# A change to a kernel

A Trainium2 kernel in raw Bass. Each change is traced through the code before it is run; then its result is given, and at the end why.

## The inputs

From the reference program:

~~~python
D_MODEL = 1024
BATCH = 1
SEQ = 512
DEPTH = 2
GRID_W = 64
CTX_LEN = 256
N_MIXERS = 3
CHUNK = 64
CONV_K = 3
Q_BLOCK = 128
ROPE_BASE = 10000.0
EPS = 1e-6
ADA_CHUNKS = 6
GDN_HEADS = 8
GDN_HEAD_K = 128
GDN_HEAD_V = 128
GDN_KW = GDN_HEADS * GDN_HEAD_K
GDN_VW = GDN_HEADS * GDN_HEAD_V
GDN_IN = 2 * GDN_KW + 2 * GDN_VW + 4 * GDN_HEADS
SSD_INNER = 2 * D_MODEL
SSD_HEAD_DIM = 64
SSD_HEADS = SSD_INNER // SSD_HEAD_DIM
SSD_GROUPS = 8
SSD_STATE = 128
SSD_GN = SSD_GROUPS * SSD_STATE
SSD_CONV_CH = SSD_INNER + 2 * SSD_GN
SSD_IN = SSD_INNER + SSD_CONV_CH + 2 * SSD_HEADS
MLA_HEADS = 16
MLA_NOPE = 64
MLA_ROPE = 32
MLA_V = 64
MLA_Q_RANK = 768
MLA_KV_RANK = 256
MLA_IN = MLA_Q_RANK + MLA_KV_RANK + MLA_ROPE
N_EXPERTS = 16
EXPERT_FF = 1024
EC_CAPACITY = 2
F32 = jnp.float32
FOX_HEADS = 8
FOX_HEAD_DIM = 64
FOX_WIDTH = FOX_HEADS * FOX_HEAD_DIM
POOL_WINDOWS = (2, 4, 8, 16)
POOL_GROUPS = len(POOL_WINDOWS)
POOL_WIDTH = D_MODEL - FOX_WIDTH
LRU_WIDTH = D_MODEL
def setup_inputs(seed=0):
    out = dict(first_inputs(seed))
    for name, value in second_inputs(seed + 1).items():
        if name != "x":
            out[name + "_2"] = value
    return out
def setup_inputs(seed=0):
    import zlib
    import numpy as np
    out = dict(_drawn_inputs(seed))
    spreads = {}
    factors = {'gdn_norm_g': 2.979,
     'ssd_conv_b': 3.357,
     'ssd_d': 3.058,
     'od_b_a_2': 58.953,
     'od_b_x_2': 25.003,
     'norm2_g': 2.932}
    for name, (base, spread) in spreads.items():
        noise = np.random.default_rng([zlib.crc32(name.encode()), seed]).standard_normal(out[name].shape)
        drawn = base * np.exp(spread * noise) if base else spread * noise
        out[name] = __import__('jax').numpy.asarray(drawn.astype(out[name].dtype))
    for name, factor in factors.items():
        out[name] = (out[name] * factor).astype(out[name].dtype)
    return out
~~~

## The kernel

This version passes the check below. Parts that the changes do not touch are left out, as marked.

~~~python
from contextlib import ExitStack, contextmanager
import numpy as np
import concourse.bass as bass
from concourse import mybir
F32 = mybir.dt.float32
U32 = mybir.dt.uint32
ALU = mybir.AluOpType
ACT = mybir.ActivationFunctionType
AX = mybir.AxisListType
P = 128
D = 1024
KT = D // P
# ... lines 13 to 15 left out
TC, TX = NC // P, NX // P
# ... lines 17 to 35 left out
class Marks:
    def __init__(self, sem, *names):
        self.sem, self.names = sem, names
    def skip_step(self, engine):
        engine.sem_inc(self.sem, len(self.names))
    def at(self, step, name):
        return step * len(self.names) + self.names.index(name) + 1
class StepMarks:
    def __init__(self, sem, steps):
        self.sem, self.steps = sem, steps
    def at(self, step, name):
        return sum(len(names) for names in self.steps[:step]) + self.steps[step].index(name) + 1
MOST_EXTRA = 6
class Ring:
# ... lines 50 to 56 left out
        self.slot, self.before, self.times, self.turn = [], [], [], []
        self.last, self.count, self.turns, self.next = {}, {}, {}, 0
    def plan(self, name, source, slot=None):
        n = len(self.loads)
        if slot is None:
# ... lines 62 to 64 left out
        self.loads.append(source if isinstance(source, tuple) else (source,))
# ... lines 66 to 77 left out
    def parts(self, n):
        slot, sources = self.slot[n], self.loads[n]
        if len(sources) == 1:
            return [self.part(slot, sources[0].shape)]
        _, a, b = sources[0].shape
        whole = self.place(slot)[:, 0:len(sources) * a * b].rearrange("p (a m b) -> p a m b", m=len(sources), b=b)
        return [whole[:, :, m, :] for m in range(len(sources))]
    def view(self, name):
        n = self.index[name]
        sources = self.loads[n]
        if len(sources) == 1:
            return self.parts(n)[0]
        _, a, b = sources[0].shape
        return self.place(self.slot[n])[:, 0:len(sources) * a * b].rearrange("p (a m b) -> p a m b", m=len(sources), b=b)
# ... lines 92 to 94 left out
    def claim(self, engine, name):
        n = self.index[name]
        engine.wait_ge(self.used[self.slot[n]], self.turn[self.before[n]])
    def done(self, engine, name):
        n = self.index[name]
        engine.wait_ge(self.used[self.slot[n]], self.turn[n])
    def used_up(self, name):
        return self.used[self.slot[self.index[name]]]
    def feed(self, sp, last):
        end = -1 if last is None else self.index[last]
        while self.issued < len(self.loads):
            n = self.issued
            before, slot = self.before[n], self.slot[n]
            if (before is not None and before > end) or slot - self.slots >= len(self.extra):
                break
            if before is not None:
                sp.wait_ge(self.used[slot], self.turn[before])
            for target, source in zip(self.parts(n) if self.loads[n] else (), self.loads[n]):
                sp.dma_start(target, source).then_inc(self.arrived[slot], 16)
            self.issued += 1
class Core:
# ... lines 116 to 119 left out
    def sb(self, ctx, name, *shape):
        self.buffers += 1
        return ctx.enter_context(self.nc.sbuf_tensor(f"{name}_b{self.buffers}", [P, *shape], F32))
    @contextmanager
    def stage(self, *names):
        self.stages += 1
        sems = [self.nc.alloc_semaphore(name=f"{n}_s{self.stages}") for n in names]
        with self.nc.Block() as block:
            yield (block, *sems)
        self.nc.clear_and_free_semaphores(sems)
        self.nc.all_engine_barrier()
# ... lines 131 to 137 left out
def place_constants(core):
    nc, ctx, dram = core.nc, core.ctx, core.dram
    core.ident = core.sb(ctx, "ident", P)
    core.ones = core.sb(ctx, "ones", P)
    core.tri = core.sb(ctx, "tri", 2, P)
    core.strict = core.sb(ctx, "strict", 2, P)
    core.level = core.sb(ctx, "level", len(LEVELS), P)
    core.iota = core.sb(ctx, "iota", 2 * CAPX)
    core.zero = core.sb(ctx, "zero", 1)
    core.eps = core.sb(ctx, "eps", 1)
    core.col0, at = {}, 0
    for name, _ in VECTORS:
        core.col0[name] = at
        at += int(np.prod(dram[name].shape)) // P
    core.cols = core.sb(ctx, "cols", at)
    width = {n: int(np.prod(dram[n].shape)) for n in HEADED}
    core.heads = core.sb(ctx, "heads", sum(width.values()))
    core.head, first = {}, 0
    for n in HEADED:
        core.head[n] = core.heads[:, first:first + width[n]]
        first += width[n]
    core.c2 = core.sb(ctx, "c2", KT, 2)
def constants(core, X):
    with core.stage("columns_loaded", "heads_loaded", "made") as (block, columns_loaded, heads_loaded, made):
# ... lines 162 to 169 left out
        def _(pool):
# ... lines 171 to 173 left out
            pool.memset(core.eps[:], EPS)
# ... lines 175 to 186 left out
            for n, s in enumerate(LEVELS):
# ... lines 188 to 192 left out
            for n, s in enumerate(LEVELS):
# ... lines 194 to 205 left out
        def _(act):
            act.wait_ge(columns_loaded, 16)
            for i, name in enumerate(("c", "c_ctx")):
# ... lines 209 to 211 left out
def columns(core, name, index=0, count=KT):
# ... lines 213 to 216 left out
def ada_multiply(core, pe, bank, name, lane=0, first=True, last=True):
# ... lines 218 to 224 left out
def ada_turn(core, pe, target, rows, tiles):
    for c in range(4):
        last = pe.matmul(target[:, c, :], rows[:, c * P:(c + 1) * P], core.ada_pick[:, 0:2 * tiles], start=True, stop=True)
# ... lines 228 to 241 left out
class Renorm:
# ... lines 243 to 245 left out
    def __init__(self, core, own, sems, groups, X, ready, bank, junk, xn=None, hT=None, factor=None, shift=None, M=None,
                 gain=None, residual=True, scalar_rows=(0,), free=None):
        names = (self.POST if M else ()) + (self.PRE if hT else ())
        self.sem = dict(zip(names, sems))
        self.core, self.groups, self.X, self.M, self.gain, self.residual = core, groups, X, M, gain, residual
        self.ready, self.bank, self.junk, self.xn, self.hT = ready, bank, junk, xn, hT
        self.factor, self.shift, self.scalar_rows, self.free = factor, shift, scalar_rows, free
        n = sum(len(g) for g in groups)
# ... lines 254 to 258 left out
    def first(self, g):
        return sum(len(x) for x in self.groups[:g])
    def numbers(self, g):
        return slice(self.first(g), self.first(g + 1))
    def rows(self, g):
        return [(q, self.first(g) + q, t) for q, t in enumerate(self.groups[g])]
    def on_scalar(self, g, q):
        return g * len(self.scalar_rows) + sum(x <= q for x in self.scalar_rows)
    def on_vector(self, g, q):
        return self.first(g) + q + 1 - self.on_scalar(g, q)
    def square(self, act, source, sums, n, sem):
        if self.junked:
            act.wait_ge(*self.junked)
        act.activation(self.junk, source, ACT.Square, accum_out=sums[:, n:n + 1]).then_inc(sem, 1)
# ... lines 273 to 277 left out
    def post_root(self, act, g):
        c = self.numbers(g)
        act.wait_ge(self.sem["post_mean"], g + 1)
        act.activation(self.post_rms[:, c], self.post_ss[:, c], ACT.Sqrt).then_inc(self.sem["post_rooted"], 1)
    def weigh(self, dve, rows):
        for q, n, t in rows:
            dve.wait_ge(self.sem["post_squared"], n + 1)
            dve.tensor_tensor(self.M(t), self.M(t), self.gain, ALU.mult).then_inc(self.sem["gained"], 1)
    def post_inverse(self, dve, g):
        c = self.numbers(g)
        if self.residual:
# ... lines 289 to 292 left out
        if self.residual:
# ... lines 294 to 296 left out
    def join(self, dve, g):
        dve.wait_ge(self.sem["post_inverse"], g + 1)
        for q, n, t in self.rows(g):
            if self.residual:
# ... lines 301 to 303 left out
            else:
                dve.scalar_tensor_tensor(out=self.M(t), in0=self.M(t), scalar=self.post_inv[:, n:n + 1], in1=self.gain,
                                         op0=ALU.mult, op1=ALU.mult).then_inc(self.sem["gained"], 1)
    def wait_joined(self, engine, g, q):
        if not self.M:
            self.ready(engine, g, q)
        else:
            engine.wait_ge(self.sem["joined" if self.residual else "gained"], self.first(g) + q + 1)
# ... lines 312 to 315 left out
    def pre_root(self, act, g):
        c = self.numbers(g)
        act.wait_ge(self.sem["mean"], g + 1)
        act.activation(self.rms[:, c], self.ss[:, c], ACT.Sqrt).then_inc(self.sem["rooted"], 1)
# ... lines 320 to 342 left out
    def wait_scaled(self, engine, g, q):
        if q in self.scalar_rows:
            engine.wait_ge(self.sem["scaled_on_scalar"], self.on_scalar(g, q))
        else:
            engine.wait_ge(self.sem["scaled_on_vector"], self.on_vector(g, q))
    def turn(self, pe, g, after=None):
        for q, n, t in self.rows(g):
            self.wait_scaled(pe, g, q)
            if after is not None:
# ... lines 352 to 359 left out
    def move_on_scalar(self, act, g):
        for q, n, t in self.rows(g):
            act.wait_ge(self.sem["turned"], 2 * n + 1)
            for k in range(4):
                source, target = self.bank(g, q, 0)[:, k * P:(k + 1) * P], self.hT(t)[:, k, :]
                f = self.factor(t)[:, k:k + 1]
                if self.shift:
                    last = act.activation(target, source, ACT.Identity, scale=f, bias=self.shift(t)[:, k:k + 1])
                else:
                    last = act.activation(target, source, ACT.Copy, scale=f)
# ... lines 370 to 383 left out
class TailNorm(Renorm):
# ... lines 385 to 387 left out
    def __init__(self, core, own, sems, groups, X, ready, bank, junk, M, gain, hT=None, factor=None):
        Renorm.__init__(self, core, own, (), groups, X, ready, bank, junk, hT=None, factor=factor, M=None, gain=gain)
        self.sem = dict(zip(self.POST + (self.PRE if hT else ()), sems))
        self.M, self.hT = M, hT
        n = sum(len(g) for g in groups)
# ... lines 393 to 398 left out
    def early_weigh(self, dve, g):
        c = self.numbers(g)
        for q, n, t in self.rows(g):
            dve.wait_ge(self.sem["early_squared"], n + 1)
            dve.tensor_tensor(self.M(t)[:, :self.HALF], self.M(t)[:, :self.HALF], self.gain[:, :self.HALF], ALU.mult) \
# ... lines 404 to 406 left out
    def square(self, act, source, sums, n, sem):
        if self.junked:
            act.wait_ge(*self.junked)
        act.activation(self.junk[:, :source.shape[-1]], source, ACT.Square, accum_out=sums[:, n:n + 1]).then_inc(sem, 1)
# ... lines 411 to 415 left out
    def weigh(self, dve, rows):
        for q, n, t in rows:
            dve.wait_ge(self.sem["post_squared"], n + 1)
            dve.tensor_tensor(self.M(t)[:, self.HALF:], self.M(t)[:, self.HALF:], self.gain[:, self.HALF:], ALU.mult) \
# ... lines 420 to 450 left out
def opening(core, own, X, last_load):
    mod = core.mods[0]
    hT = core.sb(own, "hT", KT, T)
    groups = [[t, t + 1] for t in range(0, TT, 2)]
    n_first = 4 * ADA_FIRST
    with ExitStack() as inner, core.stage("laid", "rows_moved", "rows_turned", "biased", "factored", *Renorm.PRE) as (
            block, laid, rows_moved, rows_turned, biased, factored, *sems):
# ... lines 458 to 461 left out
        def ready(engine, g, q):
            engine.wait_ge(core.input_loaded[g], 16 * len(groups[g]))
        steps = Renorm(core, inner, sems, groups, lambda t: X[:, t, :], ready,
# ... lines 465 to 477 left out
                if j == 1:
                    steps.turn(pe, 0)
            pe.wait_ge(rows_moved, 1)
            ada_turn(core, pe, ada_columns(by_column, ADA_FIRST), rows[:], ADA_FIRST).then_inc(rows_turned, 1)
            pe.wait_ge(biased, 1)
            steps.turn(pe, 1)
            steps.turn(pe, 2, 0)
        @block.scalar
        def _(act):
            steps.pre_square(act, 0)
            for g in range(len(groups)):
                steps.pre_root(act, g)
                if g + 1 < len(groups):
                    steps.pre_square(act, g + 1)
                steps.scale_on_scalar(act, g)
            act.wait_ge(factored, 1)
            for g in range(len(groups)):
                steps.move_on_scalar(act, g)
        @block.vector
        def _(dve):
            dve.memset(core.c32[:], 0.0).then_inc(laid, 1)
            dve.wait_ge(laid, 1)
            at = GROUP - 2
            dve.tensor_copy(core.c32[:, at:at + KT * GROUP].rearrange("p (k n) -> p k n", n=GROUP)[:, :, 0:2], core.c2[:]) \
                .then_inc(laid, 1)
            dve.tensor_reduce(core.ada_pick[:], core.ident[:].rearrange("p (q i) -> p i q", i=GROUP)[:, 0:2 * SIDES, :],
                              AX.X, ALU.add).then_inc(laid, 1)
            for g in range(len(groups)):
                steps.pre_inverse(dve, g)
                steps.scale_on_vector(dve, g)
            core.ring.done(dve, f"ada0_{ADA_FIRST - 1}")
            dve.tensor_copy(rows[:], products[:]).then_inc(rows_moved, 1)
            dve.wait_ge(rows_turned, 1)
            dve.tensor_tensor(mod[:, 0:n_first, :].rearrange("p (j c) i -> p j c i", c=4), ada_by_tile(by_column, ADA_FIRST),
                              ada_bias(core, 0, 0, n_first).rearrange("p (j c) i -> p j c i", c=4), ALU.add) \
                .then_inc(biased, 1)
            dve.wait_ge(biased, 1)
            ada_factor(core, dve, 0, 0).then_inc(factored, 1)
            dve.wait_ge(factored, 1)
            for g in range(len(groups)):
                steps.move_on_vector(dve, g)
    return hT
def norm_rows(core, X, groups, sources, hT, factor, shift, xn, last_load, gain_source=None):
    names = (Renorm.POST if gain_source is not None else ()) + Renorm.PRE
    G = len(groups)
    with ExitStack() as own, core.stage("gain_loaded", *[f"loaded{g}" for g in range(G)], *names) as (
            block, gain_loaded, *sems):
# ... lines 525 to 535 stand in the diff
                for target, source in sources(g):
                    sp.dma_start(target, source).then_inc(loaded[g], 16)
            if gain is not None:
                sp.dma_start(gain[:], gain_source.partition_broadcast(P)).then_inc(gain_loaded, 16)
            core.ring.feed(sp, last_load)
        @block.scalar
        def _(act):
            if gain is not None:
# ... lines 544 to 549 stand in the diff
                if g + 1 < G:
                    steps.pre_square(act, g + 1)
                steps.scale_on_scalar(act, g)
                if g:
                    steps.move_on_scalar(act, g - 1)
            steps.move_on_scalar(act, G - 1)
        @block.vector
        def _(dve):
            if gain is not None:
                dve.wait_ge(gain_loaded, 16)
                for g in range(G):
                    steps.post_inverse(dve, g)
                    steps.join(dve, g)
            for g in range(G):
                steps.pre_inverse(dve, g)
                steps.scale_on_vector(dve, g)
                if g:
                    steps.move_on_vector(dve, g - 1)
            steps.move_on_vector(dve, G - 1)
        @block.tensor
        def _(pe):
            for g in range(G):
                steps.turn(pe, g, g - 2 if g >= 2 else None)
CV = T + 2
HALF_T = T // 2
SEQ0 = NC + 2
def norm_twice(core, X, M, hT, factor, last_load, gain, inv):
    names = ("weighed", "squared", "squared_on_vector", "summed", "rooted", "inverted", "scaled_on_scalar",
             "scaled_on_vector", "turned", "moved_on_scalar", "moved_on_vector")
    with ExitStack() as own, core.stage(*names) as (
            block, weighed, squared, squared_on_vector, summed, rooted, inverted, scaled_on_scalar,
            scaled_on_vector, turned, moved_on_scalar, moved_on_vector):
        junk = core.sb(own, "squares", 2, D)
        ss, means, roots = (core.sb(own, name, 2, 2, 2) for name in ("sum_squares", "means", "roots"))
        G = TX // 2
        def bank(t, i):
            return core.bank[2 * t + i]
        @block.sync
        def _(sp):
            core.ring.feed(sp, last_load)
        @block.scalar
        def _(act):
            def square(n, source, target):
                if n:
                    act.wait_ge(squared, n)
                act.activation(junk[:, 0, :], source, ACT.Square, accum_out=target).then_inc(squared, 1)
            def root(g):
                act.wait_ge(summed, 3 * g + 3)
                act.activation(roots[:, g], means[:, g], ACT.Sqrt).then_inc(rooted, 1)
# ... lines 599 to 607 left out
            for g in range(G):
# ... lines 609 to 617 left out
        def _(dve):
            def weigh(t):
                dve.tensor_tensor(M[:, t, :], X[:, t, :], gain, ALU.mult).then_inc(weighed, 1)
# ... lines 621 to 646 left out
            for g in range(G):
# ... lines 648 to 671 left out
class ConvTable:
    def __init__(self, units, sides):
        self.units, self.slots, self.place, self.made = units, [], {}, []
        firsts = products = combined = 0
        for u, (_, _, _, kind, _) in enumerate(units):
# ... lines 677 to 683 left out
            for n, part in enumerate(parts):
# ... lines 685 to 713 left out
def conv_project(core, hT, units, taps, bias, last_load, token_blocks, S, side=(), complete=False, skip=None, chain=None, claim=None):
    nc = core.nc
    with ExitStack() as own, core.stage("product", "token_sums", "weight_sums", "first_copied", "combined", "padded",
# ... lines 717 to 732 left out
        U = core.sb(own, "conv_parts", 3, HALF_T)
        side_rows = core.sb(own, "side_rows", 512) if side else None
        side_layers = [(layer, [j for j, (x, _) in enumerate(side) if x == layer]) for layer in sorted({x for x, _ in side})]
        N = len(units)
# ... lines 737 to 745 left out
        def tiles_before(u, kind):
            return 2 * sum(k == kind for k in kinds[:u])
        def padded_at(u, tile):
            return 2 * sum(not table.seven(v) for v in range(u)) + tile + 1
# ... lines 750 to 762 left out
        def last_of_load(u):
            return u == N - 1 or units[u + 1][0] != units[u][0]
# ... lines 765 to 773 left out
        def _(pe):
            def wait_bank(u, part):
                before = table.before(u, part)
                if before is None:
# ... lines 778 to 831 left out
            def turn(u, tile):
# ... lines 833 to 837 left out
                for h, (a, b) in enumerate(turn_runs):
# ... lines 839 to 876 left out
            for u, (name, _, _, kind, _) in enumerate(units):
# ... lines 878 to 895 left out
                else:
# ... lines 897 to 901 left out
                    if decays and u == 1:
                        decays.sum(pe)
# ... lines 904 to 915 left out
            for place in range(3):
                posts(N - 1, place)
        @block.scalar
        def _(act):
# ... lines 920 to 930 left out
            def lay(u, tile):
# ... lines 932 to 938 left out
                else:
                    for h in range(2):
                        part = ("tile", tile, h)
                        act.wait_ge(product, table.product(u, part))
                        for target, a, b in halves_of(r, h == 0):
                            last = act.activation(target, acc(u, part, HALF_T)[:, a:b], ACT.Copy)
# ... lines 945 to 947 left out
            def silu(u, tile):
                _, _, ch, kind, target = units[u]
                cols = late_cols if kind == "late" else slice(0, CV)
                act.wait_ge(convolved, 3 * (2 * u + tile + 1))
                out = target[tile] if kind in ("plain", "late") else cv[:, tile, cols]
                act.activation(out, cv[:, tile, cols], ACT.Silu,
                               bias=bias(ch + tile) if bias else 0.0).then_inc(activated, 1)
            def root(u):
# ... lines 956 to 961 left out
                act.activation(rt, square_sums, ACT.Sqrt, bias=core.eps[:, 0:1]).then_inc(rooted, 1)
            act.wait_ge(blank, 1)
            for u in range(N):
# ... lines 965 to 992 left out
            silu(N - 1, 0)
            silu(N - 1, 1)
            root(N - 1)
        @block.vector
        def _(dve):
# ... lines 998 to 1018 left out
            def into_rows(u, name, tile, first_half, one, x):
                dve.wait_ge(convolved, 3 * (2 * (u - 1) + tile + 1))
                for target, a, b in halves_of(raw[:, tile, :], first_half):
                    last = dve.tensor_tensor(target, one[:, a:b], acc(u, ("product", x, 0), HALF_T)[:, a:b], ALU.add)
# ... lines 1023 to 1103 left out
            def store(u, tile):
# ... lines 1105 to 1107 left out
                for h, (a, b) in enumerate(turn_runs):
# ... lines 1109 to 1128 left out
            for u in range(1, N):
# ... lines 1130 to 1160 left out
            if table.seven(N - 1):
                make(N - 1, "c12")
            norm(N - 2)
            for tile in range(2):
                convolve(N - 1, tile)
            for tile in range(2):
                square(N - 1, tile)
            for tile in range(2):
                store(N - 1, tile)
            invert(N - 1)
            norm(N - 1)
# ... lines 1172 to 1184 left out
class Narrow:
    def __init__(self, core, own, n, tokens, banks):
        self.core, self.n = core, n
# ... lines 1188 to 1213 left out
    def copy(self, dve, multiplied, copied):
        for r, ((a, b), bank) in enumerate(zip(self.runs, self.banks)):
            dve.wait_ge(multiplied, r + 1)
            dve.tensor_copy(self.parts[:, a:b], bank[:, 0:b - a]).then_inc(copied, 1)
    def turn(self, pe, acc, copied):
        for r, (a, b) in enumerate(self.runs):
# ... lines 1220 to 1232 left out
class DecayChain:
# ... lines 1234 to 1237 left out
        self.core, self.load, self.H, self.n, self.bias, self.a_log, self.dec = core, load, H, n, bias, a_log, dec
# ... lines 1239 to 1247 left out
    def begin(self, sems):
        (self.laid, self.multiplied, self.copied, self.turned, self.on_vector, self.on_scalar, self.summed) = sems
# ... lines 1250 to 1257 left out
    def sum(self, pe):
        pe.wait_ge(self.on_vector, 5)
        for d in (FWD, BWD):
            pe.matmul(self.sums[:, :, d, :], self.core.tri[:, d, :], self.dec.g[:, :, d, :], start=True, stop=True)
        pe.matmul(self.wholes, self.core.ones[:], self.flat(self.dec.g), start=True, stop=True).then_inc(self.summed, 1)
# ... lines 1263 to 1315 left out
GQ = 4
def delta_scan(core, qT, kT, V, O, dec, h0, last_load):
# ... lines 1318 to 1335 left out
    with ExitStack() as own, core.stage("pe_f", "pe_b", "dve_f", "dve_b", "act_f", "act_b", "pool_f", "pool_b",
# ... lines 1337 to 1351 left out
        U = core.sb(own, "d_u", 2, GQ, P)
# ... lines 1353 to 1356 left out
        G = core.sb(own, "d_gap", 2, GQ, P)
# ... lines 1358 to 1388 left out
        def wait(engine, marks, s, name):
            engine.wait_ge(marks.sem, marks.at(s, name))
# ... lines 1391 to 1404 left out
        def _(pool):
            def attention(s):
                for d in (FWD, BWD):
# ... lines 1408 to 1410 left out
                    pool.tensor_tensor(AT[:, d], G[:, d], over_heads(core.tri[:, d, :]), ALU.mult) \
                        .then_inc(pom[d].sem, 1)
            for s in steps():
                for n, size in enumerate(SMALL):
# ... lines 1415 to 1430 left out
        def _(pe):
# ... lines 1432 to 1480 left out
            for s in steps():
# ... lines 1482 to 1512 left out
                for n, size in enumerate(LEVELS):
# ... lines 1514 to 1561 left out
        def _(act):
            for s in steps():
                for d in (FWD, BWD):
# ... lines 1565 to 1573 left out
                    for h in range(GQ):
                        last = act.activation(G[:, d, h, :], rows[:, h, :], ACT.Abs, scale=-1.0,
# ... lines 1576 to 1578 left out
                    act.activation(E[:, d], G[:, d], ACT.Exp, scale=-1.0).then_inc(acm[d].sem, 1)
# ... lines 1580 to 1613 left out
        def _(dve):
# ... lines 1615 to 1670 left out
            for s in steps():
                for d in (FWD, BWD):
                    wait(dve, pem[d], s, "qk")
                    dve.tensor_tensor(G[:, d], B[d][2], E[:, d], ALU.mult).then_inc(dvm[d].sem, 1)
# ... lines 1675 to 1735 left out
def gemm_seven(core, src, groups, tiles, evac, last_load, T, on_scalar=False, tail=None, heads=None, begun=(0, 0)):
# ... lines 1737 to 1741 left out
    loads = [(j, r, load, n // 2, sum(m for _, m in group[:r])) for j, group in enumerate(groups)
             for r, (load, n) in enumerate(group)]
    units = [(i, p) for i in range(len(loads)) for p in range(pairs)]
    u0 = len(units) - pairs
    with ExitStack() as own, core.stage("token_sums", "weight_sums", "plain", "product", "combined", "first_copied",
# ... lines 1747 to 1751 left out
        def rows_ready(engine, g, q):
            engine.wait_ge(moved, 2 * (u0 + g) + q + 1)
        def rows_ready_early(engine, u):
            engine.wait_ge(moved, 2 * u + 2)
# ... lines 1756 to 1759 left out
        joins = steps is not None and steps.M is not None
        renews = joins and steps.hT is not None
        turns = steps is not None and not joins
        halves = sum(n for n, _ in enumerate(loads) if loads[n][0] == 0 and loads[n + 1][0] == 1) * pairs
# ... lines 1764 to 1796 left out
        def _(pe):
            for u, (i, p) in enumerate(units):
# ... lines 1799 to 1804 left out
                if u == 0:
                    w = ring.view(load)
                    for side, tile in enumerate((p, p + pairs)):
# ... lines 1808 to 1857 left out
        def evacuate(engine, u, links):
            def linked(instruction):
                links[0] += 1
                instruction.then_inc(link, 1)
                engine.wait_ge(link, links[0])
# ... lines 1863 to 1865 left out
            for side, tile in enumerate((p, p + pairs)):
                if u == 0:
                    engine.wait_ge(plain, side + 1)
                if not on_scalar and 2 * u + side:
                    engine.wait_ge(moved, 2 * u + side)
                part = core.bank[side][:] if u == 0 else at[:, 2 * side:2 * side + 2, :].rearrange("p n c -> p (n c)")
                evac(engine, linked, j, r, tiles[tile], part).then_inc(moved, 1)
# ... lines 1873 to 1933 left out
        def _(dve):
# ... lines 1935 to 1989 left out
            for u, (i, p) in enumerate(units):
# ... lines 1991 to 2041 left out
class JoinTail:
    def __init__(self, core, own, X, M, gain_source, hT=None, factor=None, out=None, following=None):
        self.following = following
        self.core, self.X, self.M, self.gain_source, self.hT = core, X, M, gain_source, hT
        self.factor, self.out = factor, out
        self.gain = core.sb(own, "gain_row", D)
        self.junk = core.sb(own, "squares", D)
    def names(self):
        return ("gain_loaded", "rows_stored") + TailNorm.POST + (TailNorm.PRE if self.hT is not None else ())
    def steps(self, core, own, sems, groups, ready, bank):
        self.gain_loaded, self.rows_stored, *rest = sems
        hT = self.hT
        return TailNorm(core, own, rest, groups, lambda t: self.X[:, t, :], ready, bank, self.junk[:],
                        lambda t: self.M[:, t, :], self.gain[:],
                        (lambda t: hT[:, :, tile_cols(t)]) if hT is not None else None, lambda t: self.factor)
# ... lines 2057 to 2061 left out
    def load(self, sp):
        sp.dma_start(self.gain[:], self.gain_source.partition_broadcast(P)).then_inc(self.gain_loaded, 16)
    def wait_rows(self, dve):
        pass
    def wait_loaded(self, dve):
        dve.wait_ge(self.gain_loaded, 16)
    def store(self, sp, steps, g):
        if self.out is not None:
# ... lines 2070 to 2072 left out
    def end(self, sp, groups):
        if self.out is not None:
            sp.wait_ge(self.rows_stored, 16 * TX)
class RouteTail:
    def __init__(self, core, X, source, first, xn, hT, junk, keep=False):
        self.core, self.X, self.source, self.first, self.xn, self.hT, self.junk = core, X, source, first, xn, hT, junk
# ... lines 2079 to 2083 left out
    def steps(self, core, own, sems, groups, ready, bank):
        self.rows_loaded, self.normed_stored, *self.rows_stored = sems[:5]
        self.groups = groups
        def free(engine, g, q):
            if self.in_place(g):
                engine.wait_ge(self.rows_stored[g], 32)
        return Renorm(core, own, sems[5:], groups, self.row, ready, bank, self.junk,
# ... lines 2091 to 2096 left out
    def load(self, sp):
        for t in range(self.first, TT):
            sp.dma_start(self.row(t), self.source(t)).then_inc(self.rows_loaded, 16)
# ... lines 2100 to 2121 left out
class Heads:
# ... lines 2123 to 2125 left out
        self.core, self.y, self.yT, self.gate, self.streams, self.first = core, y, yT, gate, streams, first
# ... lines 2127 to 2129 left out
    def begin(self, own, sems, tiles, cols, moved, combined):
        (self.gate_spread, self.gate_copied, self.squared, self.mean, self.rooted, self.inverse, self.gated,
         self.turned, self.turned_on_scalar, self.turned_on_vector) = sems
# ... lines 2133 to 2156 left out
    def rows(self, v):
        return [(q, 2 * v + q, t - self.first) for q, t in enumerate(self.tiles[v])]
# ... lines 2159 to 2173 left out
class DeltaHeads(Heads):
# ... lines 2175 to 2188 left out
    def on_scalar(self, act, v):
        if v == 0:
            act.wait_ge(self.mean, 1)
            act.activation(self.rms[:], self.ss[:], ACT.Sqrt).then_inc(self.rooted, 1)
# ... lines 2193 to 2224 left out
class BlockHeads(Heads):
# ... lines 2226 to 2264 left out
    def end_scalar(self, act):
        act.wait_ge(self.mean, 2)
        act.activation(self.rms[:], self.rms[:], ACT.Sqrt).then_inc(self.rooted, 1)
# ... lines 2268 to 2288 left out
def add_parts(M):
    def evac(dve, linked, j, r, t, part):
        target = M[:, t, j * 512:(j + 1) * 512]
        if r == 0:
            return dve.tensor_copy(target, part)
        return dve.tensor_tensor(target, target, part, ALU.add)
    return evac
def swiglu_up(core, hT, hid, T, loads, last_load, following):
# ... lines 2297 to 2302 left out
    with ExitStack() as own, core.stage("plain", "token_sums", "weight_sums", "product", "combined", "activated", "stored",
# ... lines 2304 to 2319 left out
        def _(pe):
            for u, (name, _, _, c, _) in enumerate(units):
# ... lines 2322 to 2373 left out
        def _(dve):
# ... lines 2375 to 2385 left out
            def combine(u):
                name, part, f, _, last_of_load = units[u]
                at = C[:, u % 2]
                if part == "gate":
                    before = [n for n in range(u - 1) if units[n][1] == "gate" and n % 2 == u % 2]
                    if before:
                        dve.wait_ge(activated, sum(units[n][1] == "gate" for n in range(before[-1] + 1)))
                else:
                    before = [n for n in range(u - 1) if units[n][1] == "gate" and n % 2 == u % 2]
                    if before:
                        dve.wait_ge(activated, sum(units[n][1] == "gate" for n in range(before[-1] + 1)))
                    if u >= 2:
                        dve.wait_ge(stored, sum(units[n][1] == "up" for n in range(u - 1)))
# ... lines 2399 to 2413 left out
                if part == "up":
                    gates = sum(units[n][1] == "gate" and units[n][2] <= f for n in range(u))
# ... lines 2416 to 2433 left out
class EvenJobs:
    START = [("ev_v", t) for t in range(TX)] + [("ev_k", 0), ("ev_q", 0)]
    GROUPS = len(WINDOWS)
    def __init__(self, parts):
        self.jobs, self.at, self.pooled_at, self.scaled_at = list(self.START), {}, {}, {}
        last = self.GROUPS - 1
        for p in range(last):
            for n, load in enumerate(("ev_k", "ev_q", "ev_u")):
# ... lines 2442 to 2457 left out
    def plain(self, n):
        return sum(load != "mix" for load, _ in self.jobs[:n + 1])
    def number(self, load, c):
        return self.plain(self.jobs.index((load, c)))
def even_mix(core, hT, QT, KT_, U, V, uT, aT, last_load, late):
    pairs, parts, lead, groups = FH // 2, NX // FD, WINDOWS[-1], len(WINDOWS)
# ... lines 2464 to 2466 left out
    with ExitStack() as own, core.stage(
# ... lines 2468 to 2491 left out
        def target(load, c):
# ... lines 2493 to 2495 left out
        def _(sp):
# ... lines 2497 to 2502 left out
            for p in range(pairs):
                for r, h in enumerate(heads):
# ... lines 2505 to 2512 left out
        def _(pe):
# ... lines 2514 to 2562 left out
            def values(p):
# ... lines 2564 to 2566 left out
                for j in range(TX):
                    for r, h in enumerate(heads):
# ... lines 2569 to 2600 left out
        def _(act):
            def move_job(n):
# ... lines 2603 to 2610 left out
                act.activation(target(load, c), core.bank[6 + n % 2][:], ACT.Copy,
# ... lines 2612 to 2646 left out
        def _(dve):
# ... lines 2648 to 2652 left out
            def pool_rows(g):
# ... lines 2654 to 2657 left out
                source, size, n = U[:, b, :], 1, 0
                while size < window:
                    rows = Ws[:, n % 2, :]
                    linked(dve.tensor_copy(rows[:, 0:size], source[:, 0:size]))
                    linked(dve.tensor_tensor(rows[:, size:], source[:, size:], source[:, 0:lead + NX - size], ALU.add))
                    source, size, n = rows, 2 * size, n + 1
                linked(dve.scalar_tensor_tensor(out=pooled[:, b, :], in0=source[:, lead:], scalar=1.0 / window,
                                                in1=U[:, b, lead:], op0=ALU.mult, op1=ALU.subtract))
                linked(dve.tensor_tensor(pooled[:, b, 0:lead], source[:, lead:2 * lead], inv[:, g, :], ALU.mult))
# ... lines 2667 to 2696 left out
            for g, window in enumerate(WINDOWS):
# ... lines 2698 to 2730 left out
def odd_mix(core, hT, raw, xr, gate, y, last_load):
    tiles = LD // P
    taps = core.col0["od_conv_w_2"]
    with ExitStack() as own, core.stage("projected", "moved", "blank", "convolved", "softened", "soft_made", "gates",
# ... lines 2735 to 2790 left out
        def _(act):
# ... lines 2792 to 2805 left out
            for k in range(KT):
# ... lines 2807 to 2822 left out
                act.activation(th[:, b, :], th[:, b, :], ACT.Sqrt).then_inc(rooted, 1)
# ... lines 2824 to 2878 left out
def route(core, hT, sets, layer, rows, row_parts, gates, gate, last_load, slot_tokens=None):
    nt = sum(len(tiles) for tiles, _, _, _ in sets)
    used = sum(cap for _, cap, _, _ in sets)
    groups = used // GROUP
    with ExitStack() as own, core.stage("summed", "dve_done", "exped", "turned", "link", "back", "laid",
# ... lines 2884 to 2906 left out
        def _(pe):
# ... lines 2908 to 2913 left out
            for n, (a, b) in enumerate(runs):
# ... lines 2915 to 2935 left out
        def _(dve):
# ... lines 2937 to 2946 left out
            if slot_tokens is not None:
# ... lines 2948 to 2956 left out
            for n, (a, b) in enumerate(runs):
                linked(dve.tensor_copy(affT[0:NE, a * P:b * P], core.bank[1 + n][0:NE, 0:(b - a) * P]))
            at = 0
            for tiles, cap, first, _ in sets:
                cols = slice(at, at + len(tiles) * P)
                source = affT[0:NE, cols]
                for n in range(cap // 8):
                    eight = slice(first + 8 * n, first + 8 * n + 8)
                    linked(dve.max(best[0:NE, eight], source))
                    linked(dve.max_index(found[0:NE, eight], best[0:NE, eight], source))
                    if n < cap // 8 - 1:
                        target = left[0:NE, n % 2, cols]
                        linked(dve.match_replace(target, best[0:NE, eight], source, -1.0))
                        source = target
# ... lines 2971 to 2985 left out
            if slot_tokens is None:
# ... lines 2987 to 3000 left out
COLS = D // TILES
# ... lines 3002 to 3015 left out
def moe(core, layer, parts, rows, row_parts, gates, gate, last_load, slot_tokens=None, X=None):
    ring = core.ring
    slots = sum(cap for _, _, cap in parts)
    groups = slots // GROUP
    which_of = [which for which, _, cap in parts for _ in range(cap // GROUP)]
    target = core.x_dram.rearrange("t (c n) -> (t c) n", n=COLS)
    lanes = [slice(c * GROUP, (c + 1) * GROUP) for c in range(TILES)]
    with ExitStack() as own, core.stage("fetched_even", "fetched_odd", "tokens_turned", "tokens_moved", "activated",
# ... lines 3024 to 3036 left out
        if X is not None:
            number = core.sb(own, "token_number", NX)
            spots = core.sb(own, "slot_spots", groups, NX)
        def token_bank(k):
            if X is not None:
# ... lines 3042 to 3055 left out
        def _(pool):
# ... lines 3057 to 3061 left out
            if X is not None:
# ... lines 3063 to 3065 left out
            for n in range(NE + 2):
# ... lines 3067 to 3069 left out
                if n >= 2 and X is None:
# ... lines 3071 to 3074 left out
                    for g in range(groups):
                        pool.indirect_dma_start(target, bass.IndirectOffsetOnAxis(row_parts[:, g, e:e + 1], 0),
                                                out[:, e % 2, g, :], None, compute_op=ALU.add).then_inc(added, 16)
            if X is None:
                pool.wait_ge(added, 16 * groups * NE)
        @block.tensor
        def _(pe):
            def turn_tokens(e):
# ... lines 3083 to 3087 left out
                if X is not None and e > 2:
# ... lines 3089 to 3109 left out
            def turn_hidden(e):
                pe.wait_ge(hidden_made, e + 1)
                if X is not None:
# ... lines 3113 to 3123 left out
            def spread_tile(e, t):
                if X is None or e < 0:
# ... lines 3126 to 3161 left out
            for e in range(NE):
# ... lines 3163 to 3166 left out
                if X is not None:
# ... lines 3168 to 3170 left out
                if X is None:
# ... lines 3172 to 3192 left out
        def _(dve):
# ... lines 3194 to 3203 left out
            def store_out(e):
                ring.done(dve, f"moe{layer}_{e}_down1")
                if e >= 2 and X is None:
# ... lines 3207 to 3216 left out
            def place_slots(e):
                if X is None or e < 0:
# ... lines 3219 to 3226 left out
            def join(e, *tiles):
                if X is None or e < 0:
                    return
                for t in tiles:
# ... lines 3231 to 3233 left out
                    for c, bank in enumerate(spread_banks(e, t)):
# ... lines 3235 to 3242 left out
            for e in range(NE):
# ... lines 3244 to 3259 left out
                for b, bank in enumerate(turn):
# ... lines 3261 to 3272 left out
def ssd_scan(core, BT, CT, XS, Y, dec, g0, last_load):
    TE_SLOTS = BK_SLOTS = JOB_SLOTS = 2
    with ExitStack() as own, core.stage(
# ... lines 3276 to 3300 left out
        job_at = {u: j for j, u in enumerate(unit_of)}
# ... lines 3302 to 3307 left out
        y_count = {x: n + 1 for n, x in enumerate(y_order)}
# ... lines 3309 to 3330 left out
        def fetch(engine, j, d):
            t, g = jobs[j]
            n = ((t - TC) * 2 + d) * SH + SR * (g0 + g)
            engine.dma_start(RW[:, j % JOB_SLOTS, d], row_dram[n:n + SR, :].partition_broadcast(P)) \
# ... lines 3335 to 3475 left out
        def _(dve):
# ... lines 3477 to 3487 left out
            def add_y(t, g, source, key):
# ... lines 3489 to 3491 left out
                dve.tensor_tensor(y, y, heads64(source), ALU.add).then_inc(y_added, 1)
# ... lines 3493 to 3527 left out
def by_k(w, a, b, r0=0, r1=None):
    r1 = w.shape[0] if r1 is None else r1
    return w[r0:r1, a:b].rearrange("(k p) n -> p k n", p=P)
def plan(core):
# ... lines 3532 to 3536 left out
    def row_groups(name, w, step):
        for j in range(w.shape[1] // 512):
            for n, r in enumerate(range(0, w.shape[0], step)):
                ring.plan(f"{name}{j}_{n}", by_k(w, j * 512, (j + 1) * 512, r, min(r + step, w.shape[0])))
    def experts(layer):
# ... lines 3542 to 3546 left out
        for n, (e, part) in enumerate(expert_order()):
# ... lines 3548 to 3563 left out
    for half in range(2):
        for n, (part, tiles) in enumerate((("q", slice(0, 1)), ("k", slice(1, 5)), ("v", slice(5, None)))):
# ... lines 3566 to 3574 left out
    for half in range(2):
        ring.plan(f"ssd_lent{half}", (), slot=2)
        firsts = [SI + half * (SI // 2) + j * 512 for j in range(2)] + [2 * SI + half * 512, 2 * SI + sn + half * 512]
        for j, (part, first) in enumerate(zip((f"x{half}_0", f"x{half}_1", f"b{half}", f"c{half}"), firsts)):
# ... lines 3579 to 3598 left out
    for j, before in ((0, "od_in0"), (1, "od_ax")):
# ... lines 3600 to 3607 left out
def first_norm(core, own, source, last_load):
    hT = core.sb(own, "hT", KT, T)
    groups = [[t, t + 1] for t in range(0, TT, 2)]
    with ExitStack() as inner:
        X = core.sb(inner, "X", TT, D)
        xn = core.sb(inner, "xn", TT, D)
        norm_rows(core, lambda t: X[:, t, :], groups, lambda g: [(X[:, t, :], source(t)) for t in groups[g]],
# ... lines 3615 to 3621 left out
def gdn_layer(core, kept):
    O = kept.rearrange("p (t h c) -> p t h c", t=TT, h=GH)
    with ExitStack() as own:
        hT = opening(core, own, kept.rearrange("p (t n) -> p t n", t=TT), f"ada0_{ADA_FIRST - 1}")
        with ExitStack() as scans:
# ... lines 3627 to 3630 left out
            for half in range(2):
                h0 = half * GQ
                with ExitStack() as scan:
# ... lines 3634 to 3637 left out
                    for n, (part, kind) in enumerate((("q", "unit"), ("k", "unit"), ("v", "turn"))):
# ... lines 3639 to 3641 left out
                    with ExitStack() as sums:
# ... lines 3643 to 3653 left out
        with ExitStack() as sums:
# ... lines 3655 to 3665 left out
def ssd_layer(core, kept):
    Y = kept.rearrange("p (t h c) -> p t h c", t=TX, h=SH)
    with ExitStack() as own:
        hT = first_norm(core, own, lambda t: core.x_dram[t * P:(t + 1) * P, :], f"moe0_{NE - 1}_down1")
        with ExitStack() as scans:
# ... lines 3671 to 3673 left out
            for half in range(2):
                with ExitStack() as scan:
# ... lines 3676 to 3681 left out
                    for n, (part, kind, target) in enumerate((("b", "plain", BT), ("c", "late", CT))):
                        units += [(f"ssd_{part}{half}", c, SI // P + n * SG + half * HG + c, kind,
                                   [target[:, x, :] for x in (c, c + 1)]) for c in range(0, HG, 2)]
# ... lines 3685 to 3692 left out
                    with ExitStack() as sums:
# ... lines 3694 to 3710 left out
        with ExitStack() as sums:
# ... lines 3712 to 3717 left out
        groups = [[(f"ssd_out{j}_{n}", KT) for n in range(SI // D)] for j in range(2)]
# ... lines 3719 to 3726 left out
def moe_layer(core, layer, tiles, hT, lent=(), X=None):
# ... lines 3728 to 3733 left out
    with ExitStack() as own:
        more = core.sb(own, "weight_ring_extra", EXPERT_SLOTS[layer] - len(lent), SLOT)
        core.ring.extra = [more[:, n, :] for n in range(EXPERT_SLOTS[layer] - len(lent))] + list(lent)
        rows = own.enter_context(core.nc.sbuf_tensor(f"slot_rows_{layer}", [P, NE], U32))
        groups = sum(cap for _, cap, _, _ in sets) // GROUP
# ... lines 3739 to 3741 left out
        slot_tokens = core.sb(own, "slot_tokens", groups, NE) if X is not None else None
        route(core, hT, sets, layer, rows, row_parts, gates, gate, f"router{layer}" if X is None else "normed_rows",
              slot_tokens)
        moe(core, layer, parts, rows, row_parts, gates, gate, f"moe{layer}_{NE - 1}_down1", slot_tokens, X)
        core.ring.extra = []
def copy_parts(M):
    return lambda dve, linked, j, r, t, part: dve.tensor_copy(M[:, t, j * 512:(j + 1) * 512], part)
def swiglu_layer(core, X, M, hT, layer, following):
    with ExitStack() as own:
# ... lines 3751 to 3756 left out
        groups = [[(f"ffn{layer}_down{j}_{r}", min(KT, DFF // P - r * KT)) for r in range(steps)] for j in range(2)]
# ... lines 3758 to 3761 left out
def even_layer(core, X, M, hT, catT, following, late):
    with ExitStack() as own:
        with ExitStack() as inner:
            QT = core.sb(inner, "qT", 4, NX)
            KTt = core.sb(inner, "kT", 4, NX)
            U = core.sb(inner, "u", 2, WINDOWS[-1] + NX)
# ... lines 3768 to 3782 left out
def second_start(core, X, M, hT, catT):
# ... lines 3784 to 3786 left out
    gain = later[:, 0:D]
# ... lines 3788 to 3801 left out
def program(nc, dram, out):
    with ExitStack() as ctx:
        core = Core(nc, ctx, dram)
        core.ring = Ring(nc, ctx, 3)
        core.x_dram = nc.dram_tensor("residual", (T, D), F32, kind="Internal").ap()
        core.row_dram = nc.dram_tensor("decay_rows", ((TT - TC) * 2 * SH, P), F32, kind="Internal").ap()
        core.h_dram = nc.dram_tensor("normed", (T, D), F32, kind="Internal").ap()
# ... lines 3809 to 3823 left out
        core.mod, core.factor = second
        with ExitStack() as second_layer:
            kept = core.sb(second_layer, "heads_out", TX * SI)
            ssd_layer(core, kept[:])
            X, M = (kept[:, n * TX * D:(n + 1) * TX * D].rearrange("p (t n) -> p t n", t=TX) for n in range(2))
# ... lines 3829 to 3865 left out
~~~

## The check

Each version is built for the chip and then run in the instruction-level simulator with its race detector on. The run must end, and the outputs must be finite and agree with the reference within bounds. A version can fail by a data race, a semaphore race, a deadlock, NaN or inf, wrong values, a read of memory that it has not written, or a refusal by the build. The simulator fills memory that was never written with NaN and refuses most reads of bytes that still belong to an earlier tile.

## Change 1, to the kernel above

~~~diff
--- before.py
+++ after.py
@@ -525,11 +525,12 @@
         loaded, sems = sems[:G], sems[G:]
         gain = core.sb(own, "gain_row", D) if gain_source is not None else None
         junk = core.sb(own, "squares", D)
+        unused = core.sb(own, "unused_root", 1)
         def ready(engine, g, q):
-            engine.wait_ge(loaded[g], 16 * len(groups[g]))
+            engine.wait_ge(loaded[g], 16 * (q + 1))
         steps = Renorm(core, own, sems, groups, X, ready, lambda g, q, i: core.bank[4 * (g % 2) + 2 * q + i], junk[:],
                        xn, hT, factor, shift, X if gain is not None else None,
-                       gain[:] if gain is not None else None, residual=False)
+                       gain[:] if gain is not None else None, residual=False, scalar_rows=())
         @block.sync
         def _(sp):
             for g in range(G):
@@ -544,6 +545,7 @@
                 for g in range(G):
                     steps.post_square(act, g)
                     steps.post_root(act, g)
+            act.activation(unused[:], core.eps[:], ACT.Sqrt)
             steps.pre_square(act, 0)
             for g in range(G):
                 steps.pre_root(act, g)
~~~

### Trace

1. Hunks in order.
 - `unused = core.sb(own, "unused_root", 1)` adds a 4-byte-per-partition SBUF buffer.
 - `ready` changes from `16 * len(groups[g])` to `16 * (q + 1)` on `loaded[g]`. It guards rows of X.
 - `scalar_rows=()` goes to `Renorm`. It touches `scaled_on_scalar`, `scaled_on_vector` and the xn rows.
 - `act.activation(unused[:], core.eps[:], ACT.Sqrt)` is added ahead of `steps.pre_square(act, 0)`. It carries no semaphore.

2. The new buffer costs 4 bytes of data per partition, whatever rounding applies. No total can be formed from the printed lines. The growth is small, so the sum is skipped.

3. Added activation. Is its input written? `pool.memset(core.eps[:], EPS)` stands in `constants`, inside `core.stage`, which ends in `self.nc.all_engine_barrier()`. The read by norm_rows in a later stage is therefore ordered. The input is [P, 1] F32 in SBUF and the output is [P, 1] F32 in SBUF, which is legal for ScalarE. Nothing else names `unused`, so no reader needs a wait. Its neighbours write junk and sums, which are other bytes. The Block and barrier close the stage before `own` frees the buffer. This is a table preload and is harmless.

4. `scalar_rows=()`: do the counts stay consistent? `on_scalar(g, q)` = g * 0 + 0 = 0. `on_vector(g, q)` = first(g) + q + 1. With groups of two, (0,0) gives 1, (0,1) gives 2, (1,0) gives 3 and (2,1) gives 6. `wait_scaled` takes the `else` branch for every q, so PE waits for `scaled_on_vector` 1 to 6. The vector must issue six increments. The body of `scale_on_vector` is left out. `on_vector` is written generally and fits one increment per row not in `scalar_rows`. `scaled_on_scalar` is then neither raised nor waited for by `wait_scaled`. ACT's later `move_on_scalar` waits for `turned` >= 2n + 1, which depends on PE and then on DVE. DVE runs `pre_inverse` and `scale_on_vector` for g ahead of `move_on_vector(g - 1)`, so no printed wait closes a cycle.

5. The `ready` wait. Who raises `loaded[g]`? The sync block runs `for target, source in sources(g): sp.dma_start(target, source).then_inc(loaded[g], 16)`. In `first_norm`, `sources` is `[(X[:, t, :], source(t)) for t in groups[g]]` and groups are `[[t, t + 1] for t in range(0, TT, 2)]`. So for g = 0, two DMAs go out with no wait between them, X[:, 0, :] and X[:, 1, :], each adding 16 to `loaded[0]`. The same holds for g = 1 (tiles 2 and 3) and for the last group.

6. Old wait: 32 on `loaded[0]`, which only both full completions reach. New waits: q = 0 needs 16 and q = 1 needs 32. For q = 1 the set of increments is still unique. For q = 0, is 16 met only by tile 0's DMA? Both DMAs are in flight on the sync queue. The Trainium skill's DMA page says completion is not FIFO per issuing engine. It also says two DMAs in flight that share one semaphore can fill a count of 16 with parts of each, leaving the first one's data partly stale. So 16 can come from tile 0, from tile 1, or from a mix. No line closes this: SP has no wait between the two starts.

7. Is the q = 0 wait really executed? `wait_joined` calls `self.ready(engine, g, q)` when `self.M` is false, which is the case without a gain. The caller lines of `pre_square` and `post_square` are left out. Whichever one applies must order the first read of X through `ready`, because it is the only printed wait on `loaded[g]`. With a gain, `post_square` reads X before anything is joined, so `ready` serves there as well. ACT's Square of row 0 would then run behind `loaded[0] >= 16`, while `X[:, 0, :]` may still be being written.

8. Does ordering from another place cover it? The first ACT action of the stage is the unused Sqrt, then the square for (0,0). Only the ambiguous wait stands before it. The later 32 wait for q = 1 comes after row 0 has been read. For g = 1 the same pattern repeats with `loaded[1]`. If the vector engine scales row 0 later, `mean` for the group depends on both squares, hence on 32, so that read is covered. The exposed read is ACT's Square of row 0.

9. Weighing. The table preload and the scaling move show no fault in the printed lines. The wait for 16 on a semaphore that two unordered DMAs each raise by 16 is a wait that different increments can meet. It exists on every schedule and is met at the first group. The data race on X row 0 follows from that same wait and ranks second. The forecast is that the detector reports a semaphore race on `loaded0`.

Verdict before the run: it fails with a semaphore race (chance of passing: 6 in 100).

### Result

The version failed with a semaphore race.

~~~text
SemaphoreRace: Activation (I-15412) waits for semaphore $122 loaded0_s11 >= 16, which can be met by SP (I-15402) (incremented it to 16) and also by SP (I-15403) (incremented it to 32): on hardware the wait may pass after either.
~~~

## Trying a fix

Step 6 found this: semaphore $122, loaded0_s11, takes 16 from each of SP I-15402 and I-15403, and Activation I-15412 is the >= 16 wait. A repair must identify the row that landed; one semaphore per row does so for every group and keeps row-wise starting.

~~~diff
--- before.py
+++ after.py
@@ -521,12 +521,13 @@
     names = (Renorm.POST if gain_source is not None else ()) + Renorm.PRE
     G = len(groups)
-    with ExitStack() as own, core.stage("gain_loaded", *[f"loaded{g}" for g in range(G)], *names) as (
+    R = sum(len(tiles) for tiles in groups)
+    with ExitStack() as own, core.stage("gain_loaded", *[f"loaded{n}" for n in range(R)], *names) as (
             block, gain_loaded, *sems):
-        loaded, sems = sems[:G], sems[G:]
+        loaded, sems = sems[:R], sems[R:]
         gain = core.sb(own, "gain_row", D) if gain_source is not None else None
         junk = core.sb(own, "squares", D)
         unused = core.sb(own, "unused_root", 1)
         def ready(engine, g, q):
-            engine.wait_ge(loaded[g], 16 * (q + 1))
+            engine.wait_ge(loaded[steps.first(g) + q], 16)
         steps = Renorm(core, own, sems, groups, X, ready, lambda g, q, i: core.bank[4 * (g % 2) + 2 * q + i], junk[:],
                        xn, hT, factor, shift, X if gain is not None else None,
@@ -535,6 +536,6 @@
         def _(sp):
             for g in range(G):
-                for target, source in sources(g):
-                    sp.dma_start(target, source).then_inc(loaded[g], 16)
+                for q, (target, source) in enumerate(sources(g)):
+                    sp.dma_start(target, source).then_inc(loaded[steps.first(g) + q], 16)
             if gain is not None:
                 sp.dma_start(gain[:], gain_source.partition_broadcast(P)).then_inc(gain_loaded, 16)
~~~

Each load semaphore now has one DMA and one increment of 16, so a wait for 16 identifies its row and full landing. `first_norm` lists sources in group order. The remaining risks are another caller's left-out source order, three more semaphores for six rows, and left-out Renorm code that may ask `ready` for one row but read another. The empty `scalar_rows` could also hide a later fault. These risks look small beside the closed race. Chance of passing: 86 in 100.

The patched version passed the check.

The pass confirms that each load wait now has a single source and that `scalar_rows=()` and the early Sqrt hold alongside it; no chip ran it. The patch cures the fault and keeps the row-wise start, at the price of one semaphore per row instead of per group. "A repair must identify the row that landed" is too strong: waiting for the group's total, 32, also closes the race, but gives up the row-wise start.

## Why change 1 failed

The Trainium skill's DMA page decides it: completion is not FIFO per issuing engine, and DMAs in flight on one semaphore can fill a count with parts of each. Before the change the wait asked for the group's total, which needs every load in full. A chip is exposed too: ACT could square row 0 of X while its load is partly landed.

The trace in hindsight. The forecast was right. Steps 5 and 6 decided it, and they hold. Step 4 rested on the left-out body of `scale_on_vector`, and step 7 on the left-out callers in `pre_square` and `post_square`; the message settles that ACT executes the wait for 16. The patched version keeps both `scalar_rows=()` and the unused Sqrt, and its pass bears out steps 3 and 4 in the simulator. The data race on row 0 of X, ranked second in step 9, was not reported; with a semaphore for each row its cause is gone as well.

To carry over. When a wait on a semaphore shared by several in-flight DMAs is lowered from their total to a partial count, check whether anything orders their completions; if nothing does, order them, give each DMA its own semaphore, or keep waiting for the total.
